# A change to a kernel

A Trainium2 kernel in Tile. Each change is traced through the code before it is run; then its result is given, and at the end why.

## The inputs

From the reference program:

~~~python
D_MODEL = 1024
BATCH = 1
SEQ = 512
DEPTH = 1
GRID_W = 64
N_Q_HEADS = 16
N_KV_HEADS = 4
HEAD_DIM = 64
ROPE_THETA = 10000.0
Q_BLOCK = 128
SSD_EXPAND = 2
D_INNER = SSD_EXPAND * D_MODEL
SSD_HEAD_DIM = 64
N_SSD_HEADS = D_INNER // SSD_HEAD_DIM
N_SSD_GROUPS = 4
D_STATE = 128
D_CONV = 5
CHUNK = 128
D_FF = 4 * D_MODEL
EPS = 1e-6
ATTN_Q_DIM = N_Q_HEADS * HEAD_DIM
ATTN_KV_DIM = N_KV_HEADS * HEAD_DIM
CONV_DIM = D_INNER + 2 * N_SSD_GROUPS * D_STATE
D_IN_PROJ = ATTN_Q_DIM + 2 * ATTN_KV_DIM + CONV_DIM + D_INNER + 2 * N_SSD_HEADS + 2 * D_MODEL
DEPTH_2 = 2
N_A = max(1, DEPTH_2 // 2)
N_B = DEPTH_2 - N_A
D_RNN = 1280
RNN_BLOCKS = 10
RNN_BW = D_RNN // RNN_BLOCKS
CONV_WIDTH = 4
LRU_C = 8.0
N_HEADS = 8
QK_NOPE = 128
QK_ROPE = 64
V_DIM = 128
KV_RANK = 256
Q_RANK = 384
ATTN_SCALE = (QK_NOPE + QK_ROPE) ** -0.5
_drawn_inputs = setup_inputs
def setup_inputs(seed=0):
    out = dict(first_inputs(seed))
    for name, value in second_inputs(seed + 1).items():
        if name != "x":
            out[name + "_2"] = value
    return out
def setup_inputs(seed=0):
    import zlib
    import numpy as np
    out = dict(_drawn_inputs(seed))
    spreads = {}
    factors = {'norm1_w': 8.0,
     'norm2_w': 5.822,
     'q_norm_w': 8.0,
     'k_norm_w': 8.0,
     'conv_b': 8.0,
     'ssd_D': 8.0,
     'ssd_norm_w': 8.0,
     'norm_a_2': 4.027,
     'b_rg_2': 8.0,
     'b_ig_2': 8.0,
     'norm_kv_2': 8.0,
     'kv_norm_2': 8.0,
     'norm_b_2': 8.0,
     'q_norm_2': 8.0,
     'final_norm_2': 2.839}
    for name, (base, spread) in spreads.items():
        noise = np.random.default_rng([zlib.crc32(name.encode()), seed]).standard_normal(out[name].shape)
        drawn = base * np.exp(spread * noise) if base else spread * noise
        out[name] = __import__('jax').numpy.asarray(drawn.astype(out[name].dtype))
    for name, factor in factors.items():
        out[name] = (out[name] * factor).astype(out[name].dtype)
    return out
~~~

## The kernel

This version passes the check below. Parts that the changes do not touch are left out, as marked.

~~~python
from contextlib import ExitStack, contextmanager
import concourse.bass as bass
import concourse.tile as tile
from concourse import mybir
F32 = mybir.dt.float32
F32R = mybir.dt.float32r
AF = mybir.ActivationFunctionType
ALU = mybir.AluOpType
AX = mybir.AxisListType
PSUM = bass.MemoryType.PSUM
T = 512
NT = 4
EPS = 1e-6
SCALE_B = (128 + 64) ** -0.5
NEG = -1.0e30
FIRST = [4, 5, 0, 1]
NSSD = 18
NF = 14
NATT = 11
NMLP = 34
NRG = 34
NMLA = 40
NW = 4
MODA = [1, 4]
ATT = ["qg q q qg q q q q".split(), "q qg q q qg q q q".split(), "q qg q q qg q q q".split(), "g - - g - - g -".split()]
Q0 = 2
CORE = "S0 S1 M0 S2 S3 M1 S4 S5 M2 M3 Y0 M4 M5 Y1 M6 M7 Y2 Y3"
NC = 18
LO = {"start": 4, "ssd": 4, "attn": 4, "merge": 4, "mlp": 4, "rglru": 4, "mla_in": 4, "mla": 4}
ENG = {"ew": "gpsimd", "ssq": "gpsimd", "st": "gpsimd", "yo": "gpsimd", "sq": "gpsimd", "res": "gpsimd", "norm": "gpsimd",
       "norm2": "gpsimd", "a2": "gpsimd", "accS": "gpsimd", "hsplit": "gpsimd"}
FB = [32, 0]
def r32(ap):
    return ap.bitcast(F32)
class Build:
    def __init__(self, tc, ctx, a, out, dbg=None):
        self.tc, self.nc, self.a, self.out, self.dbg = tc, tc.nc, a, out, dbg or {}
        enter = ctx.enter_context
        self.mm = enter(tc.tile_pool(name="mm", bufs=4, space=PSUM))
        self.px = enter(tc.tile_pool(name="px", bufs=4, space=PSUM))
        self.n = 0
        self.stack = []
        self.lo_n = 0
        self.lo_pool = 4
        self.tag = "t"
    @contextmanager
    def phase(self, nt=0, nbig=0, side="left", nw=0, nf=0):
        i = self.nm("p")
        with ExitStack() as st:
            def pool(n, bufs):
                return st.enter_context(self.tc.tile_pool(name=n + i, bufs=bufs, side=side, reuse_waits="tile"))
            p = {"sm": pool("sm", 2), "c": pool("c", 1)}
            if nt:
                p["t"] = pool("t", nt)
            if nf:
                p["f"] = pool("f", nf)
            if nbig:
                p["big"] = pool("big", nbig)
            if nw:
                p["wr"], p["wh"], p["wl"] = [pool(x, nw) for x in ("wr", "wh", "wl")]
            self.stack.append(p)
            yield
            self.stack.remove(p)
    def e(self, k):
        return getattr(self.nc, ENG[k])
    @contextmanager
    def fills(self):
        self.tag = "f"
        yield
        self.tag = "t"
    def pool(self, k):
        return next(p[k] for p in reversed(self.stack) if k in p)
    def nm(self, s):
        self.n += 1
        return f"{s}{self.n}"
    def c(self, shape, name, dt=F32, pool=None):
        return (pool or self.pool("c")).tile(shape, dt, name=name, tag=name)
    def t(self, name="t", dt=F32, shape=(128, 512)):
        return self.pool(self.tag).tile(list(shape), dt, tag="t", name=self.nm(name))
    def big(self, name, dt=F32):
        return self.pool("big").tile([128, 8, 512], dt, tag="big", name=self.nm(name))
    def ps(self, shape=(128, 512), name="px"):
        return self.px.tile(list(shape), F32, tag="px", name=self.nm(name))
    def pm(self, shape=(128, 512), name="pm"):
        return self.mm.tile(list(shape), F32, tag="mm", name=self.nm(name))
    def small(self, shape, tag, dt=F32, bufs=2):
        return self.pool("sm").tile(list(shape), dt, tag=tag, name=self.nm(tag), bufs=bufs)
    def dump(self, name, ap):
        if name in self.dbg:
            self.nc.sync.dma_start(out=self.dbg[name], in_=ap)
    def weight(self, ap):
# ... lines 92 to 95 left out
        raw = self.pool("wr").tile([128, 1024], F32, tag="wr", name=self.nm("wr"))
        hi = self.pool("wh").tile([128, 1024], F32R, tag="wh", name=self.nm("wh"))
        lo = self.pool("wl").tile([128, 1024], F32R, tag="wl", name=self.nm("wl"))
        v = [x[:, :n].rearrange("p (k m) -> p k m", k=ap.shape[1]) for x in (raw, hi, lo)]
        nc.sync.dma_start(out=v[0], in_=ap)
        nc.scalar.copy(out=hi[:, :n], in_=raw[:, :n])
        self.lo_n += 1
        eng = nc.gpsimd if (self.lo_n * self.lo_pool) % 12 < self.lo_pool else nc.vector
        eng.tensor_tensor(out=lo[:, :n], in0=raw[:, :n], in1=r32(hi[:, :n]), op=ALU.subtract)
        return v[1], v[2]
    def split(self, hi, lo, src, eng=None):
        self.nc.scalar.copy(out=hi, in_=src)
        (eng or self.nc.vector).tensor_tensor(out=lo, in0=src, in1=r32(hi), op=ALU.subtract)
    def mm3(self, out, lh, ll, rh, rl, start, stop):
        m = self.nc.tensor.matmul
        m(out, lhsT=lh, rhs=rh, start=start, stop=False)
        m(out, lhsT=lh, rhs=rl, start=False, stop=False)
        m(out, lhsT=ll, rhs=rh, start=False, stop=stop)
    def gemm_cm(self, blocks, rhs, evac, halves=0, kouter=0):
        m = 0
        while m < len(blocks):
            n = min(halves or kouter, len(blocks)) if m == 0 and (halves or kouter) else 1
            pss = [self.pm() for _ in range(n)]
            ws = []
            for i in range(n):
                w = []
                for ap in blocks[m + i]:
                    wh, wl = self.weight(ap)
                    w += [(wh[:, kk], wl[:, kk]) for kk in range(ap.shape[1])]
                ws.append(w)
            kt = len(ws[0])
            cuts = [(0, 256), (256, 512)] if n > 1 and halves else [(0, 512)]
            ks = [[k] for k in range(kt)] if n > 1 and kouter else [range(kt)]
            for c0, c1 in cuts:
                for kr in ks:
                    for i in range(n):
                        for k in kr:
                            rh, rl = rhs(k)
                            self.mm3(pss[i][:, c0:c1], ws[i][k][0], ws[i][k][1], rh[:, c0:c1], rl[:, c0:c1],
                                     k == 0, k == kt - 1)
            for i in range(n):
                evac(m + i, pss[i])
            m += n
    def gemm_tm(self, blocks, lhs, evac, n, touter=False):
        for b, blk in enumerate(blocks):
            hold = touter and b == len(blocks) - 1
            pss = [self.pm() for _ in range(NT)]
            tot = sum(ap.shape[1] for ap in blk)
            ks = []
            for ap in blk:
                ws = self.weight(ap)
                ks.append([(len(ks), ws, kk) for kk in range(ap.shape[1])])
            k0 = [sum(ap.shape[1] for ap in blk[:i]) for i in range(len(blk))]
            order = [(t, i) for t in range(NT) for i in range(len(blk))] if hold else \
                [(t, i) for i in range(len(blk)) for t in range(NT)]
            for t, i in order:
                for _, (wh, wl), kk in ks[i]:
                    k = k0[i] + kk
                    lh, ll = lhs(k)
                    s = slice(t * 128, t * 128 + 128)
                    self.mm3(pss[t][:, :n], lh[:, s], ll[:, s], wh[:, kk], wl[:, kk], k == 0, k == tot - 1)
                if i == len(blk) - 1:
                    evac(b, t, pss[t][:, :n])
    def rstd(self, ss, d, tag, out=None):
        g = self.nc.gpsimd
        r = self.small(list(ss.shape), tag) if out is None else out
        g.tensor_scalar(out=r, in0=ss, scalar1=1.0 / d, scalar2=EPS, op0=ALU.mult, op1=ALU.add)
        g.tensor_tensor(out=r, in0=r, in1=self.mhalf.to_broadcast(list(ss.shape)) if len(ss.shape) == 2 else
                        self.mhalf.unsqueeze(2).to_broadcast(list(ss.shape)), op=ALU.pow)
        return r
    def setup(self):
        nc, a = self.nc, self.a
        self.eps = self.c([128, 1], "eps")
        nc.vector.memset(self.eps, EPS)
        self.mhalf = self.c([128, 1], "mhalf")
        nc.vector.memset(self.mhalf, -0.5)
        self.ident = self.c([128, 128], "ident")
        nc.sync.dma_start(out=self.ident, in_=a["k_ident"])
    def load(self, name, shape, src=None, eng=None, pool=None):
        x = self.c(shape, name + "_s", pool=pool)
        (eng or self.nc.sync).dma_start(out=x, in_=self.a[name] if src is None else src)
        return x
    def mod_tiles(self, js):
        nc = self.nc
        for j in js:
            w = self.pool("wr").tile([128, 1024], F32, tag="wr", name=self.nm("wada"))
            nc.sync.dma_start(out=w, in_=self.a["w_ada"][j])
            nc.vector.scalar_tensor_tensor(out=w, in0=w, scalar=1.0, in1=self.cs, op0=ALU.mult,
                                           op1=ALU.mult, accum_out=self.modc[:, j:j + 1])
# ... lines 185 to 214 left out
    def stats(self, name):
        return [self.stack[0]["c"].tile([128, NT], F32, name=f"{name}{i}", tag=f"{name}{i}") for i in range(3)]
# ... lines 217 to 231 left out
    def mod_setup(self):
        self.modc = self.c([128, 48], "modc")
        self.bada = self.load("b_ada", [128, 48])
        self.n1 = self.load("norm1_w", [128, 8])
        self.n2 = self.load("norm2_w", [128, 8])
    def silu_c(self):
        nc, a = self.nc, self.a
        c, th = [self.pool("wr").tile([128, 1024], F32, tag="wr", name=self.nm("c"))[0:1] for _ in range(2)]
# ... lines 240 to 248 left out
    def mod_cols(self, j0, n):
        s = slice(j0, j0 + n)
        self.nc.vector.tensor_tensor(out=self.modc[:, s], in0=self.modc[:, s], in1=self.bada[:, s], op=ALU.add)
# ... lines 252 to 291 left out
    def h(self, k):
        return self.hh[:, k], self.hl[:, k]
# ... lines 294 to 322 left out
        def evac(m, ps):
            x = self.t("dtx")
            nc.scalar.copy(out=x[0:64], in_=ps[0:64])
            p = self.ps((128, 4, 64))
            for c in range(4):
                nc.tensor.transpose(out=p[:, c], in_=x[0:64, c * 128:c * 128 + 128], identity=self.ident[0:64, 0:64])
            dr = self.t("dtr", shape=(128, 4, 64))
            nc.vector.tensor_tensor(out=dr, in0=p, in1=self.dtb.unsqueeze(1).to_broadcast([128, 4, 64]), op=ALU.add)
            dt = tk1[:, :, 64:128]
            self.softplus(dt, dr, [self.t("sp", shape=(128, 4, 64)) for _ in range(3)])
            av = self.t("av", shape=(128, 4, 64))
            nc.vector.scalar_tensor_tensor(out=av, in0=dt, scalar=-1.0,
                                           in1=self.aexp.unsqueeze(1).to_broadcast([128, 4, 64]), op0=ALU.mult,
                                           op1=ALU.mult)
            p = self.ps((128, 4, 64))
            nc.tensor.matmul(p[:, :, 0:32], lhsT=self.tri[:, 0], rhs=av[:, :, 0:32], start=True, stop=True)
            nc.tensor.matmul(p[:, :, 32:64], lhsT=self.strict, rhs=av[:, :, 32:64], start=True, stop=True)
            tot = self.ps((128, 4, 64))
            nc.tensor.matmul(tot, lhsT=self.ones, rhs=av, start=True, stop=True)
            cs = tk1[:, :, 0:64]
            nc.scalar.copy(out=cs, in_=p)
            st = self.t("cst", F32R, (128, 4, 128))
            self.split(st[:, :, 0:64], st[:, :, 64:128], cs)
            p = self.ps()
            for c in range(4):
                nc.tensor.transpose(out=p[:, c * 128:c * 128 + 128], in_=r32(st[:, c]), identity=self.ident)
            nc.scalar.copy(out=self.csb, in_=p)
            nc.scalar.activation(out=self.dcy, in_=tot, func=AF.Exp)
            nc.vector.tensor_tensor(out=tk2[:, :, 0:32], in0=tot[:, :, 0:32], in1=cs[:, :, 0:32], op=ALU.subtract)
            nc.vector.tensor_copy(out=tk2[:, :, 32:96].rearrange("p c (d h) -> p c d h", d=2),
                                  in_=cs.rearrange("p c (d h) -> p c d h", d=2)[:, :, ::-1])
            nc.vector.tensor_tensor(out=tk2[:, :, 96:128], in0=tot[:, :, 32:64], in1=cs[:, :, 32:64],
                                    op=ALU.subtract)
            nc.scalar.activation(out=tk2, in_=tk2, func=AF.Exp)
            nc.vector.tensor_tensor(out=tk2[:, :, 0:64], in0=tk2[:, :, 0:64], in1=dt, op=ALU.mult)
        wh, wl = self.weight(a["w_dt"][0])
# ... lines 359 to 363 left out
    def taps(self, ps, w, b, offs):
        nc = self.nc
        acc = self.t("acc")
        c = offs.index(0)
        nc.scalar.activation(out=acc, in_=ps, func=AF.Identity, scale=w[:, c:c + 1], bias=b)
        for j, o in enumerate(offs):
            if o:
                lo, hi = max(0, -o), min(T, T - o)
                nc.vector.scalar_tensor_tensor(out=acc[:, lo:hi], in0=ps[:, lo + o:hi + o], scalar=w[:, j:j + 1],
                                               in1=acc[:, lo:hi], op0=ALU.mult, op1=ALU.add)
        return acc
    def conv(self, m, ps):
        nc = self.nc
        acc = self.taps(ps, self.convw[:, m], self.convb[:, m:m + 1], [-2, -1, 0, 1, 2])
        th = self.t("th")
        nc.scalar.activation(out=th, in_=acc, func=AF.Tanh)
        nc.vector.scalar_tensor_tensor(out=th, in0=th, scalar=1.0, in1=acc, op0=ALU.add, op1=ALU.mult)
        return th
    def xbc(self, g, i):
        m = g * 4 + i if i < 4 else 16 + g + 4 * (i - 4)
        def evac(_, ps):
            self.xb[g][i] = self.conv(m, ps)
        self.gemm_cm([[self.a["w_xbc"][m]]], self.h, evac)
    def z(self, g, j):
        nc = self.nc
        def evac(m, ps):
            th = self.t("zt")
            nc.scalar.activation(out=th, in_=ps, func=AF.Tanh, scale=0.5)
            nc.vector.scalar_tensor_tensor(out=th, in0=th, scalar=1.0, in1=ps, op0=ALU.add, op1=ALU.mult)
            self.zt[g, j] = th
        self.gemm_cm([[self.a["w_z"][g * 4 + j]]], self.h, evac)
    def ssd_out(self, g, mp):
        nc = self.nc
        wh, wl = self.weight(self.a["w_ssd_out"][g * 4 + mp])
# ... lines 398 to 407 left out
    def ssd_core(self, g):
        nc = self.nc
        xsT, BT, CT = self.xb[g][:4], self.xb[g][4], self.xb[g][5]
        xtm = self.pool("sm").tile([128, 4, 512], F32, tag="xtm", name=self.nm("xtm"), bufs=1)
# ... lines 412 to 431 left out
        yoff = self.pool("sm").tile([128, 4, 512], F32, tag="yoff", name=self.nm("yoff"), bufs=1)
        def hb(ap):
            return ap.unsqueeze(2).to_broadcast([128, 8, 64])
        def v8(ap):
            return ap.rearrange("p (h d) -> p h d", h=8)
# ... lines 437 to 516 left out
    def ssd(self, first):
# ... lines 518 to 529 left out
        self.qk = {}
# ... lines 531 to 553 left out
        for mp in range(4):
# ... lines 555 to 557 left out
            self.ssd_out(3, mp)
        with self.fills():
            for _ in q0:
                pass
        R = self.R = self.c([128, 512], "R", pool=self.stack[-2]["c"])
        p = self.ps()
        nc.tensor.matmul(p, lhsT=self.ones, rhs=self.ssacc, start=True, stop=True)
        nc.scalar.activation(out=R, in_=p, func=AF.Sqrt, scale=1.0 / 2048, bias=self.eps)
        nc.vector.reciprocal(out=R, in_=R)
    def gate_ssd(self, m):
        nc, acc = self.nc, self.accS
        gt = []
        self.gate_tile(8 + m, gt)
        self.e("accS").tensor_tensor(out=acc[:, m], in0=acc[:, m], in1=self.R, op=ALU.mult)
        nc.vector.scalar_tensor_tensor(out=acc[:, m], in0=gt[0], scalar=1.0, in1=acc[:, m], op0=ALU.add, op1=ALU.mult)
    def gate_tile(self, m, out, t=None):
        th = (t or self.t)("gt")
        self.gemm_cm([[self.a["w_gate"][m]]], self.h,
                     lambda i, ps: self.nc.scalar.activation(out=th, in_=ps, func=AF.Tanh, scale=0.5))
        out.append(th)
    def softmax_tile(self, p, n, half=False):
        nc = self.nc
        nmax = self.small([128, 1], "nmax", bufs=4)
        nc.vector.tensor_reduce(out=nmax, in_=p, axis=AX.X, op=ALU.max, negate=True)
        e = self.t("pr")
        s = self.small([128, 1], "psum", bufs=4)
        nc.scalar.activation(out=e[:, :n], in_=p, func=AF.Exp, bias=nmax, accum_out=s)
        nc.vector.reciprocal(out=s, in_=s)
        if half:
            self.e("norm2").tensor_scalar(out=e[:, :n], in0=e[:, :n], scalar1=s, scalar2=0.5, op0=ALU.mult, op1=ALU.mult)
        else:
            self.e("norm").tensor_scalar(out=e[:, :n], in0=e[:, :n], scalar1=s, scalar2=1.0, op0=ALU.mult, op1=ALU.mult)
        return e
    def attn_tables(self, pool):
# ... lines 592 to 595 left out
        for nme in ("q", "k"):
            w = self.c([128, 2, 64], nme + "nw")
            nc.sync.dma_start(out=w, in_=a[nme + "_norm_w"].unsqueeze(0).to_broadcast([128, 2, 64]))
            A = self.c([128, 4, 64], nme + "A", pool=pool)
            B = self.c([128, 4, 64], nme + "B", pool=pool)
# ... lines 601 to 605 left out
    def qkv(self, g):
        nc, a = self.nc, self.a
        qkv = self.pool("sm").tile([128, 4, 384], F32, tag="qkv", name=self.nm("qkv"), bufs=1)
        self.gemm_tm([[a["w_qkv"][g, i] for i in range(4)]], self.h,
                     lambda b, t, ps: nc.scalar.copy(out=qkv[:, t], in_=ps), 384)
        yield
        ss = self.small([128, 4, 5], "ss5")
        for t in range(NT):
            sq = self.small([128, 320], "sq", bufs=1)
            nc.scalar.activation(out=sq, in_=qkv[:, t, 0:320], func=AF.Square)
            nc.vector.tensor_reduce(out=ss[:, t], in_=sq.rearrange("p (h d) -> p h d", h=5), axis=AX.X, op=ALU.add)
        rs = self.rstd(ss, 64, "rs5")
        vv = self.t("v", F32R, (128, 4, 128))
        self.split(vv[:, :, 0:64], vv[:, :, 64:128], qkv[:, :, 320:384])
        for t in range(NT):
            xq = qkv[:, t, 0:320].rearrange("p (h d) -> p h d", h=5)
            nc.vector.tensor_tensor(out=xq, in0=xq, in1=rs[:, t].unsqueeze(2).to_broadcast([128, 5, 64]),
                                    op=ALU.mult)
        yield
        def stack(st):
            p = self.ps()
            for t in range(NT):
                nc.tensor.transpose(out=p[:, t * 128:t * 128 + 128], in_=r32(st[:, t]), identity=self.ident)
            q = self.t("stk", F32R)
            nc.scalar.copy(out=q, in_=p)
            return q
        stk, kst = [], []
        for h in (4, 0, 1, 2, 3):
            A, B = self.tab["k" if h == 4 else "q"]
            m1 = self.small([128, 4, 64], "m1", bufs=2)
            m2 = self.small([128, 4, 64], "m2", bufs=2)
            x = qkv[:, :, h * 64:h * 64 + 64]
            x5 = x.rearrange("p t (f r e) -> p t f r e", f=2, r=2)
            B5 = B.rearrange("p t (f r e) -> p t f r e", f=2, r=2)
            o5 = m2.rearrange("p t (f r e) -> p t f r e", f=2, r=2)
            nc.vector.tensor_tensor(out=m1, in0=x, in1=A, op=ALU.mult)
            for r in range(2):
                nc.vector.tensor_tensor(out=o5[:, :, :, r], in0=x5[:, :, :, 1 - r], in1=B5[:, :, :, r], op=ALU.mult)
            nc.vector.tensor_tensor(out=m1, in0=m1, in1=m2, op=ALU.add)
            st = self.t("st", F32R, (128, 4, 128))
            if h < 4:
                self.split(st[:, :, 0:64], st[:, :, 64:128], m1)
                stk.append(stack(st))
            else:
                sl = self.t("st", F32R, (128, 4, 128))
                self.split(st[:, :, 0:64], sl[:, :, 0:64], m1)
                for x in (st, sl):
                    nc.scalar.copy(out=x[:, :, 64:128], in_=r32(x[:, :, 0:64]))
                    kst.append(stack(x))
            yield
        self.qk[g] = (stk, kst, vv)
    def heads(self, g):
        nc = self.nc
        stk, (kh, kl), vv = self.qk.pop(g)
        def scores(h):
            pr = []
            for t in range(NT):
                p = self.ps()
                s = slice(t * 128, t * 128 + 128)
                nc.tensor.matmul(p, lhsT=stk[h][:, s], rhs=kh, start=True, stop=False)
                nc.tensor.matmul(p, lhsT=stk[h][:, s], rhs=kl, start=False, stop=True)
                pr.append(self.softmax_tile(p, 512))
            return pr
        nxt = scores(0)
        yield
        for h in range(4):
            pr = nxt
            if h < 3:
                nxt = scores(h + 1)
                yield
            po = self.ps()
            for kt in range(4):
                p = self.ps()
                for t in range(NT):
                    nc.tensor.transpose(out=p[:, t * 128:t * 128 + 128], in_=pr[t][:, kt * 128:kt * 128 + 128],
                                        identity=self.ident)
                ph, pl = self.t("ph", F32R), self.t("pl", F32R)
                self.split(ph, pl, p)
                nc.tensor.matmul(po, lhsT=vv[:, kt], rhs=ph, start=kt == 0, stop=False)
                nc.tensor.matmul(po, lhsT=vv[:, kt], rhs=pl, start=False, stop=kt == 3)
            if h % 2 == 0:
                of = self.t("of")
            d = slice(64 * (h % 2), 64 * (h % 2) + 64)
            e = slice(64 * (1 - h % 2), 64 * (1 - h % 2) + 64)
            nc.scalar.copy(out=of[d], in_=po[e])
            nc.vector.tensor_tensor(out=of[d], in0=of[d], in1=po[d], op=ALU.add)
            if h % 2 == 1:
                m = g * 2 + h // 2
                self.split(self.oh[:, m], self.ol[:, m], of)
            yield
    def attention(self):
        jobs = [lambda m=m: self.gate_ssd(m) for m in range(8)]
        for g in range(4):
            nxt = self.qkv(g + 1) if g < 3 else iter(())
            for k, _ in enumerate(self.heads(g)):
                with self.fills():
                    if k in MODA:
                        self.mod_tiles([32 + g * 2 + MODA.index(k)])
                    for x in ATT[g][k]:
                        if x == "q":
                            next(nxt, None)
                        elif x == "g" and jobs:
                            jobs.pop(0)()
            with self.fills():
                for _ in nxt:
                    pass
        for f in jobs:
            f()
    def merge(self):
        nc, a = self.nc, self.a
        oh, ol, acc, mh, ml = self.oh, self.ol, self.accS, self.mh, self.ml
        for m in range(8):
            gt = []
            self.gate_tile(m, gt)
            th = gt[0]
            def evac(i, ps):
                nc.vector.scalar_tensor_tensor(out=th, in0=th, scalar=1.0, in1=ps, op0=ALU.add, op1=ALU.mult)
                nc.vector.tensor_tensor(out=th, in0=th, in1=acc[:, m], op=ALU.add)
                self.split(mh[:, m], ml[:, m], th)
            self.gemm_cm([[a["w_attn_out"][m]]], lambda k: (oh[:, k], ol[:, k]), evac)
            self.mod_tiles([40 + m])
    def gate_rows(self, j, s):
        nc, a = self.nc, self.a
        g = self.gb[j]
        if True:
            for half in range(2):
                p = self.ps()
                for k in range(4):
                    nc.tensor.matmul(p[:, k * 128:k * 128 + 128],
                                     lhsT=self.modc[:, j + half * 4 + k:j + half * 4 + k + 1].to_broadcast([128, 128]),
                                     rhs=self.ident, start=True, stop=True)
                nc.scalar.activation(out=g[:, half * 512:half * 512 + 512], in_=p, func=AF.Copy, scale=s)
    def residual_setup(self):
        nc, a = self.nc, self.a
        xb = self.big("x")
        xv = xb.rearrange("p a b -> p (a b)").rearrange("p (t d) -> p t d", t=NT)
        for t in range(NT):
            nc.sync.dma_start(out=xv[:, t], in_=a["x"][t])
        self.xv = xv
    def resid(self, gate, b, t, ps, st=None):
        nc = self.nc
        x = self.xv[:, t, b * 512:b * 512 + 512]
        if gate is not None:
            tmp = self.t("rt")
            nc.vector.tensor_tensor(out=tmp, in0=ps, in1=gate[:, b * 512:b * 512 + 512], op=ALU.mult)
            (nc.vector if st else self.e("res")).tensor_tensor(out=x, in0=x, in1=tmp, op=ALU.add)
        else:
            nc.vector.tensor_tensor(out=x, in0=x, in1=ps, op=ALU.add)
        if st:
            self.half_stats(st, x, b, t)
    def out_proj(self):
        a, mh, ml = self.a, self.mh, self.ml
        self.r2 = self.stats("r2")
        self.gemm_tm([[a["w_o"][b, i] for i in range(4)] for b in range(2)], lambda k: (mh[:, k], ml[:, k]),
                     lambda b, t, ps: self.resid(self.gb[16], b, t, ps, self.r2), 512, touter=True)
        self.dump("x1", self.xv)
    def mlp(self):
        nc, a, xv = self.nc, self.a, self.xv
        self.r3 = self.stats("r3")
        g2 = self.c([128, 8], "g2")
        nc.vector.scalar_tensor_tensor(out=g2, in0=self.modc[:, 32:40], scalar=1.0, in1=self.n2,
                                       op0=ALU.add, op1=ALU.mult)
        hh, hl = self.big("h2", F32R), self.big("h2", F32R)
        self.transpose_norm(lambda t: xv[:, t], self.r2, [(g2, self.modc[:, 24:32], hh, hl)])
        for ch in range(4):
            rt = []
            def evac(m, ps):
                r = self.t("r")
                nc.scalar.activation(out=r, in_=ps, func=AF.Relu)
                self.e("sq").tensor_tensor(out=r, in0=r, in1=r, op=ALU.mult)
                hi, lo = self.t("rh", F32R), self.t("rl", F32R)
                self.split(hi, lo, r)
                rt.append((hi, lo))
            self.gemm_cm([[a["w_mlp1"][ch * 8 + m]] for m in range(8)], lambda k: (hh[:, k], hl[:, k]), evac,
                         halves=4 if ch == 0 else 0)
            self.gemm_tm([[a["w_mlp2"][ch, b, i] for i in range(4)] for b in range(2)], lambda k: rt[k],
                         lambda b, t, ps: self.resid(self.gb[40], b, t, ps, self.r3 if ch == 3 else None), 512,
                         touter=ch == 3)
        self.dump("x2", xv)
    def rglru(self):
        nc, a = self.nc, self.a
        xv = self.xv
        self.r4 = self.stats("r4")
        na = self.load("norm_a", [128, 8])
        hh, hl = self.big("ha", F32R), self.big("ha", F32R)
        self.transpose_norm(lambda t: xv[:, t], self.r3, [(na, None, hh, hl)])
# ... lines 792 to 796 left out
        for b in (br, bi):
            nc.vector.tensor_scalar(out=b, in0=b, scalar1=0.5, scalar2=None, op0=ALU.mult)
        sp = self.c([128, 10], "sp")
        nc.vector.tensor_scalar(out=lam, in0=lam, scalar1=-1.0, scalar2=None, op0=ALU.mult)
        self.softplus(sp, lam, [self.small([128, 10], "spt", bufs=3) for _ in range(3)])
        spp = self.c([128, 10], "spp")
        spn = self.c([128, 10], "spn")
        nc.vector.tensor_scalar(out=spp, in0=sp, scalar1=4.0, scalar2=None, op0=ALU.mult)
        nc.vector.tensor_scalar(out=spn, in0=sp, scalar1=-4.0, scalar2=None, op0=ALU.mult)
        rhs = lambda k: (hh[:, k], hl[:, k])
        yT = []
        xbs, sgs = {}, {}
        def xin(i, ps):
            xbs[i] = self.taps(ps, cw[:, i], cb[:, i:i + 1], [-3, -2, -1, 0])
        def gin(i, ps):
            sgs[i] = s = self.t("sg")
            nc.scalar.activation(out=s, in_=ps, func=AF.Tanh, scale=0.5)
            nc.vector.scalar_tensor_tensor(out=s, in0=s, scalar=1.0, in1=ps, op0=ALU.add, op1=ALU.mult)
        def product(jobs, halves=0):
            self.gemm_cm([[a["w_in_a"][i + 10 * (f is gin)]] for f, i in jobs], rhs,
                         lambda m, ps: jobs[m][0](jobs[m][1], ps), halves=halves)
        product([(xin, 0), (xin, 1), (gin, 0), (gin, 1)], halves=4)
        for i0 in range(0, 10, 5):
            av, vv, ib = [], [], []
            v5 = self.pool("sm").tile([128, 5, 512], F32, tag="v5", name=self.nm("v5"), bufs=1)
            for i in range(i0, i0 + 5):
                col = lambda x: x[:, i:i + 1]
                if i >= 2:
                    product([(xin, i)])
                xb = xbs.pop(i)
                wg = self.small([128, 2, 128], "wg")
                nc.sync.dma_start(out=wg, in_=a["w_gates"][i])
                pr, pi = self.ps(), self.ps()
                nc.tensor.matmul(pr, lhsT=wg[:, 0], rhs=xb, start=True, stop=True)
                nc.tensor.matmul(pi, lhsT=wg[:, 1], rhs=xb, start=True, stop=True)
                th, ti, ty = self.t("thr"), self.t("thi"), self.t("ty")
                nc.scalar.activation(out=th, in_=pr, func=AF.Tanh, scale=0.5, bias=col(br))
                nc.scalar.activation(out=ti, in_=pi, func=AF.Tanh, scale=0.5, bias=col(bi))
                nc.scalar.activation(out=ty, in_=th, func=AF.Tanh, scale=col(spp), bias=col(spp))
                nc.scalar.activation(out=th, in_=th, func=AF.Exp, scale=col(spn), bias=col(spn))
                nc.vector.scalar_tensor_tensor(out=ti, in0=ti, scalar=1.0, in1=xb, op0=ALU.add, op1=ALU.mult)
                self.e("a2").tensor_tensor(out=xb, in0=th, in1=th, op=ALU.mult)
                nc.vector.scalar_tensor_tensor(out=v5[:, i - i0], in0=xb, scalar=1.0, in1=ty, op0=ALU.add, op1=ALU.mult)
                av.append(th)
                vv.append(v5[:, i - i0])
                ib.append(ti)
                if i >= 2:
                    product([(gin, i)])
            nc.scalar.activation(out=v5, in_=v5, func=AF.Sqrt, scale=1.0 / 16.0)
            for j in range(5):
                nc.vector.tensor_tensor(out=vv[j], in0=vv[j], in1=ib[j], op=ALU.mult)
                nc.vector.tensor_tensor_scan(out=vv[j], data0=av[j], data1=vv[j], initial=0.0, op0=ALU.mult, op1=ALU.add)
                nc.vector.tensor_tensor(out=vv[j], in0=vv[j], in1=sgs.pop(i0 + j), op=ALU.mult)
                hi, lo = self.t("yh", F32R), self.t("yl", F32R)
                self.split(hi, lo, vv[j])
                yT.append((hi, lo))
        self.gemm_tm([[a["w_out_a"][b, i] for i in range(5)] for b in range(2)], lambda k: yT[k],
                     lambda b, t, ps: self.resid(None, b, t, ps, self.r4), 512, touter=True)
        self.dump("x3", self.xv)
    def rope(self, dst_hi, dst_lo, src, cos, sin, nh):
        nc = self.nc
        cb = cos.unsqueeze(1).to_broadcast([128, nh, 32])
        sb = sin.unsqueeze(1).to_broadcast([128, nh, 32])
        m1 = self.t("rp", shape=(128, nh, 64))
        m2 = self.t("rp", shape=(128, nh, 64))
        x1, x2 = src[:, :, 0:32], src[:, :, 32:64]
        nc.vector.tensor_tensor(out=m1[:, :, 0:32], in0=x1, in1=cb, op=ALU.mult)
        nc.vector.tensor_tensor(out=m1[:, :, 32:64], in0=x2, in1=cb, op=ALU.mult)
        nc.vector.tensor_tensor(out=m2[:, :, 0:32], in0=x2, in1=sb, op=ALU.mult)
        nc.vector.tensor_tensor(out=m2[:, :, 32:64], in0=x1, in1=sb, op=ALU.mult)
        nc.vector.tensor_tensor(out=m1[:, :, 0:32], in0=m1[:, :, 0:32], in1=m2[:, :, 0:32], op=ALU.subtract)
        nc.vector.tensor_tensor(out=m1[:, :, 32:64], in0=m1[:, :, 32:64], in1=m2[:, :, 32:64], op=ALU.add)
        self.split(dst_hi, dst_lo, m1)
    def mla_in(self):
        nc, a = self.nc, self.a
        xv = self.xv
        keep = self.stack[-2]["t"]
        def kt(name):
            return keep.tile([128, 512], F32R, tag="t", name=self.nm(name))
        nkv = self.load("norm_kv", [128, 8])
        nb = self.load("norm_b", [128, 8])
        kvn = self.load("kv_norm", [128, 2])
        qn = self.load("q_norm", [128, 3])
        cos = self.load("k_cos2", [128, 4, 32])
        sin = self.load("k_sin2", [128, 4, 32])
        kh, kl = self.big("hk", F32R), self.big("hk", F32R)
        bh, bl = self.big("hb", F32R), self.big("hb", F32R)
        self.transpose_norm(lambda t: xv[:, t], self.r4,
                            [(nkv, None, kh, kl), (nb, None, bh, bl)])
        ck = self.c([128, 4, 320], "ck")
        self.gemm_tm([[a["w_dkv"][i] for i in range(4)]], lambda k: (kh[:, k], kl[:, k]),
                     lambda b, t, ps: nc.scalar.copy(out=ck[:, t], in_=ps), 320)
        cq = self.c([128, 4, 384], "cq")
        self.gemm_tm([[a["w_dq"][i] for i in range(4)]], lambda k: (bh[:, k], bl[:, k]),
                     lambda b, t, ps: nc.scalar.copy(out=cq[:, t], in_=ps), 384)
        def low_norm(src, d, gam, nme):
# ... lines 893 to 901 left out
            for k in range(d // 128):
# ... lines 903 to 907 left out
                nc.scalar.activation(out=f, in_=p, func=AF.Identity, scale=gam[:, k:k + 1])
                hi, lo = kt(nme), kt(nme)
                self.split(hi, lo, f)
                res.append((hi, lo))
            return res
        krs = [self.t("krs", F32R, (128, 4, 128)) for _ in range(2)]
        for t in range(NT):
            hi, lo = [x[:, t, 0:64].unsqueeze(1) for x in krs]
            self.rope(hi, lo, ck[:, t, 256:320].unsqueeze(1), cos[:, t], sin[:, t], 1)
        self.kr = []
        for x in krs:
# ... lines 919 to 926 left out
        self.cqT = low_norm(cq, 384, qn, "cqT")
        self.sgs = []
        def gevac(m, ps):
            sg = keep.tile([128, 512], F32, tag="t", name=self.nm("sg"))
            nc.scalar.activation(out=sg, in_=ps, func=AF.Tanh, scale=0.5)
            nc.vector.scalar_tensor_tensor(out=sg, in0=sg, scalar=1.0, in1=ps, op0=ALU.add, op1=ALU.mult)
            self.sgs.append(sg)
        self.gemm_cm([[a["w_gb"][h]] for h in range(8)], lambda k: (bh[:, k], bl[:, k]), gevac)
    def mla(self):
        nc, a, xv, ckT, cqT, kr = self.nc, self.a, self.xv, self.ckT, self.cqT, self.kr
        cosq = self.load("k_cos2", [128, 4, 32])
# ... lines 938 to 944 left out
        def qevac(b, t, ps):
            st = [self.t("qrst", F32R, (128, 4, 128)) for _ in range(2)]
            for i in range(2):
                self.rope(st[i][:, :, 0:64], st[i][:, :, 64:128],
                          ps[:, i * 256:i * 256 + 256].rearrange("p (h d) -> p h d", h=4), cosq[:, t], sinq[:, t], 4)
            qrt.append(st)
# ... lines 951 to 961 left out
        def values(i):
            vt = vts[i] = []
            def vevac(b, t, ps):
                v = self.t("v", F32R, (128, 2, 256))
                self.split(v[:, 0], v[:, 1], ps)
                vt.append(v)
            self.gemm_tm([[a["w_uv"][i]]], lambda k: ckT[k], vevac, 256)
        def prep(h):
            kn = [self.t("kn", F32R), self.t("kn", F32R)]
            self.gemm_cm([[a["w_uk"][h]]], lambda k: ckT[k], lambda m, ps: self.split(kn[0], kn[1], ps))
            qp = [self.t("qp", F32R), self.t("qp", F32R)]
            def qs(m, ps):
                nc.scalar.activation(out=qp[0], in_=ps, func=AF.Identity, scale=SCALE_B)
                nc.vector.scalar_tensor_tensor(out=qp[1], in0=ps, scalar=SCALE_B, in1=r32(qp[0]), op0=ALU.mult,
                                               op1=ALU.subtract)
            self.gemm_cm([[a["w_uqn"][h]]], lambda k: cqT[k], qs)
            qks[h] = (kn, qp)
        def scores(h):
            (kn, qp), qr = qks.pop(h), qrs[h]
            pr = prs[h] = []
            for t in range(NT):
                n = 128 * (t + 1)
                s = slice(t * 128, n)
                p = self.ps()
                self.mm3(p[:, :n], qp[0][:, s], qp[1][:, s], kn[0][:, :n], kn[1][:, :n], True, False)
                for i in range(2):
                    nc.tensor.matmul(p[:, :n], lhsT=qr[:, s], rhs=kr[i][:, :n], start=False, stop=i == 1)
                nc.vector.tensor_tensor(out=p[:, s], in0=p[:, s], in1=mask, op=ALU.add)
                pr.append(self.softmax_tile(p[:, :n], n, half=True))
        def mix(h):
            pr, vt = prs.pop(h), vts[h // 2]
            po = self.ps()
            for kt in range(4):
                p = self.ps()
                n0 = kt * 128
                for t in range(kt, NT):
                    nc.tensor.transpose(out=p[:, t * 128:t * 128 + 128], in_=pr[t][:, n0:n0 + 128],
                                        identity=self.ident)
                ph, pl = self.t("ph", F32R), self.t("pl", F32R)
                self.split(ph[:, n0:], pl[:, n0:], p[:, n0:])
                hs = slice(h % 2 * 128, h % 2 * 128 + 128)
                self.mm3(po[:, n0:], vt[kt][:, 0, hs], vt[kt][:, 1, hs], ph[:, n0:], pl[:, n0:], kt == 0, kt == 3)
            y = self.t("y")
            nc.vector.tensor_tensor(out=y, in0=self.sgs[h], in1=po, op=ALU.mult)
            yh, yl = self.t("yh", F32R), self.t("yl", F32R)
            self.split(yh, yl, y)
            ys.append((yh, yl))
        prep(0)
        prep(1)
        scores(0)
        values(0)
        for h in range(8):
            if h < 6:
                prep(h + 2)
            if h < 7:
                scores(h + 1)
            if h % 2 == 1 and h < 7:
                values(h // 2 + 1)
            mix(h)
        r5 = self.stats("r5")
        def resid(b, t, ps):
            self.resid(None, b, t, ps, r5)
            if b == 1:
                for i in range(2):
                    s = slice(i * 512, i * 512 + 512)
                    o = self.t("o")
                    nc.vector.scalar_tensor_tensor(out=o, in0=xv[:, t, s], scalar=r5[2][:, t:t + 1], in1=fb[:, s],
                                                   op0=ALU.mult, op1=ALU.mult)
                    nc.sync.dma_start(out=self.out[t * 128:t * 128 + 128, s], in_=o)
        self.gemm_tm([[a["w_out_b"][b, i] for i in range(4)] for b in range(2)], lambda k: ys[k], resid, 512, touter=True)
def emit(tc, a, out, dbg=None, stages=("b1", "b2")):
    with ExitStack() as ctx:
        b = Build(tc, ctx, a, out, dbg)
        tail = ctx.enter_context(ExitStack())
        with b.phase(), ExitStack() as inner:
            b.setup()
            if "b1" in stages:
                b.mod_setup()
                with ExitStack() as A:
                    A.enter_context(b.phase(nbig=3))
                    b.cs = b.c([128, 1024], "cs")
                    big = lambda n, p=b.pool("big"): p.tile([128, 8, 512], F32R, tag="big", name=b.nm(n))
                    b.hh, b.hl, b.accS = b.big("hh", F32R), b.big("hl", F32R), b.big("accS")
                    with b.phase(nt=9, nbig=1, nw=4):
                        b.lo_pool = LO["start"]
                        b.silu_c()
                        first = b.norm1()
                    A.enter_context(b.phase(nw=3, nf=NF))
                    with b.phase(nt=NSSD):
                        b.lo_pool = LO["ssd"]
                        b.ssd_setup()
                        b.ssd(first)
                    O = A.enter_context(ExitStack())
                    O.enter_context(b.phase(nbig=2))
                    b.oh, b.ol = b.big("oh", F32R), b.big("ol", F32R)
                    with b.phase(nt=NATT):
                        b.lo_pool = LO["attn"]
                        b.attention()
                    tail.enter_context(b.phase(nbig=1, side="right"))
                    b.lo_pool = LO["merge"]
                    b.residual_setup()
                    G = ExitStack()
                    G.enter_context(b.phase(nt=3, side="right"))
                    b.gb = {j: b.c([128, 1024], f"gb{j}") for j in (16, 40)}
                    b.mh, b.ml = big("mh"), big("ml")
                    with b.fills():
                        b.merge()
                    b.mod_cols(16, 32)
                    b.gate_rows(16, 0.5)
                    b.gate_rows(40, 1.0)
                    b.out_proj()
                inner.enter_context(b.phase(nw=NW))
                with b.phase(nt=NMLP, nbig=2):
                    b.lo_pool = LO["mlp"]
                    b.mlp()
                G.close()
            else:
                inner.enter_context(b.phase(nw=NW))
                tail.enter_context(b.phase(nbig=1, side="right"))
                xb = b.big("x")
                b.xv = xb.rearrange("p a b -> p (a b)").rearrange("p (t d) -> p t d", t=NT)
                b.r3 = b.stats("r3")
                for t in range(NT):
                    b.nc.sync.dma_start(out=b.xv[:, t], in_=a["x"][t])
                    with b.phase():
                        for i in range(2):
                            b.half_stats(b.r3, b.xv[:, t, i * 512:i * 512 + 512], i, t)
            if "b2" in stages:
                with b.phase(nt=NRG):
                    with b.phase(nbig=2):
                        b.lo_pool = LO["rglru"]
                        b.rglru()
                with b.phase(nt=20):
                    with b.phase(nbig=4, nt=4):
                        b.lo_pool = LO["mla_in"]
                        b.mla_in()
                    with b.phase(nt=NMLA):
                        b.lo_pool = LO["mla"]
                        b.mla()
def pack(i):
    import numpy as np
    f = np.float32
    i = {k: np.asarray(v) for k, v in i.items()}
    o = {}
    def cm(w):
        k, m = w.shape
        return w.reshape(k // 128, 128, m // 128, 128).transpose(2, 1, 0, 3)
    def tm(w, nb, kt):
        k, n = w.shape
        return w.reshape(k // 128 // kt, kt, 128, n // nb, nb).transpose(3, 0, 2, 1, 4)
    def col(v):
        return v.reshape(-1, 128).T
    o["x"] = i["x"].reshape(4, 128, 1024)
    o["c"] = i["c"].reshape(1, 1024)
# ... lines 1116 to 1119 left out
    q, k, v = w[:, 0:1024], w[:, 1024:1280], w[:, 1280:1536]
    o["w_qkv"] = np.stack([tm(np.concatenate([q[:, g * 256:g * 256 + 256], k[:, g * 64:g * 64 + 64],
                                              v[:, g * 64:g * 64 + 64]], 1), 384, 2)[0] for g in range(4)])
    o["w_xbc"] = cm(w[:, 1536:4608])
# ... lines 1124 to 1127 left out
    for n in ("q", "k"):
        nw = i[n + "_norm_w"][0]
        o[n + "_norm_w"] = np.stack([nw, nw[sw]])
    cw = i["conv_w"][0]
    o["conv_w"] = cw.reshape(5, 24, 128).transpose(2, 1, 0)
# ... lines 1133 to 1141 left out
    o["w_mlp1"] = cm(i["w_mlp1"][0])
    o["w_mlp2"] = np.stack([tm(i["w_mlp2"][0][n * 1024:n * 1024 + 1024], 512, 2) for n in range(4)])
    o["norm_a"] = col(i["norm_a_2"][0])
    o["w_in_a"] = cm(i["w_in_a_2"][0])
    o["conv_w_2"] = i["conv_w_2"][0].reshape(4, 10, 128).transpose(2, 1, 0)
    o["conv_b_2"] = col(i["conv_b_2"][0])
    o["w_gates"] = np.stack([i["w_rg_2"][0], i["w_ig_2"][0]], 2)
    for n in ("b_rg", "b_ig", "lru_lambda"):
        o[n] = col(i[n + "_2"][0])
# ... lines 1151 to 1166 left out
    s, l = np.arange(128)[:, None], np.arange(128)[None]
    o["k_tri"] = np.stack([s <= l, s >= l], 1).astype(f)
    o["k_mask"] = np.where(l <= s, f(0), f(NEG)).astype(f)
    sel = np.zeros((128, 64), f)
# ... lines 1171 to 1182 left out
    def tok(x):
        return x.astype(f).reshape(4, 128, -1).transpose(1, 0, 2)
# ... lines 1185 to 1187 left out
def kernel(**inputs):
    import concourse.bacc as bacc
    from concourse.bass_utils import run_bass_kernel_spmd
    arrays = pack(inputs)
    nc = bacc.Bacc("TRN2", target_bir_lowering=False, num_devices=1)
    a = {k: nc.dram_tensor("in_" + k, list(v.shape), mybir.dt.from_np(v.dtype), kind="ExternalInput").ap()
         for k, v in arrays.items()}
    out = nc.dram_tensor("out_x", [512, 1024], F32, kind="ExternalOutput").ap()
    with tile.TileContext(nc) as tc:
        emit(tc, a, out)
    r = run_bass_kernel_spmd(nc, [{"in_" + k: v for k, v in arrays.items()}], core_ids=[0])
    return r.results[0]["out_x"].reshape(1, 512, 1024)
~~~

## The check

Each version is built for the chip and then run in the instruction-level simulator with its race detector on. The run must end, and the outputs must be finite and agree with the reference within bounds. A version can fail by a data race, a semaphore race, a deadlock, NaN or inf, wrong values, a read of memory that it has not written, or a refusal by the build. The simulator fills memory that was never written with NaN and refuses most reads of bytes that still belong to an earlier tile. Tile gives a tile its slot at its first write; tiles of one tag take their slots in the order in which the code first writes them, while other ready work may be reordered; a deadlock over slots is found when the kernel is built. The race detector takes semaphore waits and drains, with what follows from them, as order. Queue order serves between TensorE's matmuls and transposes, except in the row-tile case below; on another engine it does not order a compute instruction's write after an earlier compute instruction's read, whatever the distance. It also counts as data races, when nothing orders them, two engines on one PSUM bank and 32-partition quadrant, reads included; two matmuls from different row tiles of one tiling mode into one bank and quadrant; and two Pool instructions in which different Q7 cores both read or both write the same 16 partitions, the cores being counted from each operand's start partition. A wait on an engine's compute instruction covers its earlier compute instructions. Most reads of SBUF or PSUM bytes last written under another tensor's name are refused, padding included.

## Change 1, to the kernel above

~~~diff
--- before.py
+++ after.py
@@ -14,15 +14,15 @@
 SCALE_B = (128 + 64) ** -0.5
 NEG = -1.0e30
 FIRST = [4, 5, 0, 1]
-NSSD = 18
-NF = 14
-NATT = 11
-NMLP = 34
-NRG = 34
+NSSD = 17
+NF = 16
+NATT = 14
+NMLP = 10
+NF2 = 24
+NRG = 16
 NMLA = 40
 NW = 4
-MODA = [1, 4]
-ATT = ["qg q q qg q q q q".split(), "q qg q q qg q q q".split(), "q qg q q qg q q q".split(), "g - - g - - g -".split()]
+ATT = ["qm q q q qm q qg g".split(), "qm q q q qm q qg g".split(), "qm q q q qm q qg g".split(), "gm - g - -m - - -".split()]
 Q0 = 2
 CORE = "S0 S1 M0 S2 S3 M1 S4 S5 M2 M3 Y0 M4 M5 Y1 M6 M7 Y2 Y3"
 NC = 18
@@ -654,25 +654,20 @@
                     kst.append(stack(x))
             yield
         self.qk[g] = (stk, kst, vv)
-    def heads(self, g):
-        nc = self.nc
-        stk, (kh, kl), vv = self.qk.pop(g)
+    def attention(self):
+        nc = self.nc
         def scores(h):
+            stk, (kh, kl), vv = self.qk[h // 4]
             pr = []
             for t in range(NT):
                 p = self.ps()
                 s = slice(t * 128, t * 128 + 128)
-                nc.tensor.matmul(p, lhsT=stk[h][:, s], rhs=kh, start=True, stop=False)
-                nc.tensor.matmul(p, lhsT=stk[h][:, s], rhs=kl, start=False, stop=True)
+                nc.tensor.matmul(p, lhsT=stk[h % 4][:, s], rhs=kh, start=True, stop=False)
+                nc.tensor.matmul(p, lhsT=stk[h % 4][:, s], rhs=kl, start=False, stop=True)
                 pr.append(self.softmax_tile(p, 512))
             return pr
-        nxt = scores(0)
-        yield
-        for h in range(4):
-            pr = nxt
-            if h < 3:
-                nxt = scores(h + 1)
-                yield
+        def mix(h, pr):
+            vv = self.qk[h // 4][2]
             po = self.ps()
             for kt in range(4):
                 p = self.ps()
@@ -684,33 +679,39 @@
                 nc.tensor.matmul(po, lhsT=vv[:, kt], rhs=ph, start=kt == 0, stop=False)
                 nc.tensor.matmul(po, lhsT=vv[:, kt], rhs=pl, start=False, stop=kt == 3)
             if h % 2 == 0:
-                of = self.t("of")
+                self.of = self.t("of")
+            of = self.of
             d = slice(64 * (h % 2), 64 * (h % 2) + 64)
             e = slice(64 * (1 - h % 2), 64 * (1 - h % 2) + 64)
             nc.scalar.copy(out=of[d], in_=po[e])
             nc.vector.tensor_tensor(out=of[d], in0=of[d], in1=po[d], op=ALU.add)
             if h % 2 == 1:
-                m = g * 2 + h // 2
-                self.split(self.oh[:, m], self.ol[:, m], of)
-            yield
-    def attention(self):
-        jobs = [lambda m=m: self.gate_ssd(m) for m in range(8)]
-        for g in range(4):
-            nxt = self.qkv(g + 1) if g < 3 else iter(())
-            for k, _ in enumerate(self.heads(g)):
-                with self.fills():
-                    if k in MODA:
-                        self.mod_tiles([32 + g * 2 + MODA.index(k)])
-                    for x in ATT[g][k]:
-                        if x == "q":
-                            next(nxt, None)
-                        elif x == "g" and jobs:
-                            jobs.pop(0)()
+                self.split(self.oh[:, h // 2], self.ol[:, h // 2], of)
+        gates = [lambda m=m: self.gate_ssd(m) for m in range(8)]
+        mods = list(range(32, 40))
+        def fill(what):
             with self.fills():
-                for _ in nxt:
-                    pass
-        for f in jobs:
-            f()
+                for x in what:
+                    if x == "q":
+                        next(nxt, None)
+                    elif x == "g" and gates:
+                        gates.pop(0)()
+                    elif x == "m":
+                        self.mod_tiles([mods.pop(0)])
+        pr = scores(0)
+        for h in range(16):
+            g, i = divmod(h, 4)
+            if i == 0:
+                nxt = self.qkv(g + 1) if g < 3 else iter(())
+            last = pr
+            if i == 3:
+                fill("q" * 8)
+            if h < 15:
+                pr = scores(h + 1)
+            fill(ATT[g][2 * i])
+            mix(h, last)
+            fill(ATT[g][2 * i + 1])
+        fill("g" * 8)
     def merge(self):
         nc, a = self.nc, self.a
         oh, ol, acc, mh, ml = self.oh, self.ol, self.accS, self.mh, self.ml
@@ -770,10 +771,11 @@
         for ch in range(4):
             rt = []
             def evac(m, ps):
-                r = self.t("r")
+                with self.fills():
+                    r = self.t("r")
+                    hi, lo = self.t("rh", F32R), self.t("rl", F32R)
                 nc.scalar.activation(out=r, in_=ps, func=AF.Relu)
                 self.e("sq").tensor_tensor(out=r, in0=r, in1=r, op=ALU.mult)
-                hi, lo = self.t("rh", F32R), self.t("rl", F32R)
                 self.split(hi, lo, r)
                 rt.append((hi, lo))
             self.gemm_cm([[a["w_mlp1"][ch * 8 + m]] for m in range(8)], lambda k: (hh[:, k], hl[:, k]), evac,
@@ -809,7 +811,8 @@
         def xin(i, ps):
             xbs[i] = self.taps(ps, cw[:, i], cb[:, i:i + 1], [-3, -2, -1, 0])
         def gin(i, ps):
-            sgs[i] = s = self.t("sg")
+            with self.fills():
+                sgs[i] = s = self.t("sg")
             nc.scalar.activation(out=s, in_=ps, func=AF.Tanh, scale=0.5)
             nc.vector.scalar_tensor_tensor(out=s, in0=s, scalar=1.0, in1=ps, op0=ALU.add, op1=ALU.mult)
         def product(jobs, halves=0):
@@ -847,7 +850,8 @@
                 nc.vector.tensor_tensor(out=vv[j], in0=vv[j], in1=ib[j], op=ALU.mult)
                 nc.vector.tensor_tensor_scan(out=vv[j], data0=av[j], data1=vv[j], initial=0.0, op0=ALU.mult, op1=ALU.add)
                 nc.vector.tensor_tensor(out=vv[j], in0=vv[j], in1=sgs.pop(i0 + j), op=ALU.mult)
-                hi, lo = self.t("yh", F32R), self.t("yl", F32R)
+                with self.fills():
+                    hi, lo = self.t("yh", F32R), self.t("yl", F32R)
                 self.split(hi, lo, vv[j])
                 yT.append((hi, lo))
         self.gemm_tm([[a["w_out_a"][b, i] for i in range(5)] for b in range(2)], lambda k: yT[k],
@@ -870,7 +874,7 @@
     def mla_in(self):
         nc, a = self.nc, self.a
         xv = self.xv
-        keep = self.stack[-2]["t"]
+        keep = self.pool("f")
         def kt(name):
             return keep.tile([128, 512], F32R, tag="t", name=self.nm(name))
         nkv = self.load("norm_kv", [128, 8])
@@ -1070,13 +1074,13 @@
                     b.gate_rows(16, 0.5)
                     b.gate_rows(40, 1.0)
                     b.out_proj()
-                inner.enter_context(b.phase(nw=NW))
+                inner.enter_context(b.phase(nw=NW, nf=NF2))
                 with b.phase(nt=NMLP, nbig=2):
                     b.lo_pool = LO["mlp"]
                     b.mlp()
                 G.close()
             else:
-                inner.enter_context(b.phase(nw=NW))
+                inner.enter_context(b.phase(nw=NW, nf=NF2))
                 tail.enter_context(b.phase(nbig=1, side="right"))
                 xb = b.big("x")
                 b.xv = xb.rearrange("p a b -> p (a b)").rearrange("p (t d) -> p t d", t=NT)
@@ -1091,13 +1095,12 @@
                     with b.phase(nbig=2):
                         b.lo_pool = LO["rglru"]
                         b.rglru()
-                with b.phase(nt=20):
-                    with b.phase(nbig=4, nt=4):
-                        b.lo_pool = LO["mla_in"]
-                        b.mla_in()
-                    with b.phase(nt=NMLA):
-                        b.lo_pool = LO["mla"]
-                        b.mla()
+                with b.phase(nbig=4, nt=4):
+                    b.lo_pool = LO["mla_in"]
+                    b.mla_in()
+                with b.phase(nt=NMLA):
+                    b.lo_pool = LO["mla"]
+                    b.mla()
 def pack(i):
     import numpy as np
     f = np.float32
~~~

### Trace

1. Hunks in order.
   - Constants: NSSD 18 to 17, NF 14 to 16, NATT 11 to 14, NMLP 34 to 10, NF2 = 24 new, NRG 34 to 16. MODA is dropped and ATT becomes four rows of eight strings.
   - `heads` is folded into `attention`: `scores(h)` and `mix(h, pr)` over h = 0..15, `self.qk[h // 4]` is indexed, `self.of` is kept, and `fill` replaces the enumeration.
   - `mlp` evac: r, rh, rl come from pool f.
   - `rglru`: sg, yh and yl come from f.
   - `mla_in`: `keep = self.pool("f")`.
   - `emit`: the inner phase gains `nf=NF2`, and the outer `phase(nt=20)` is gone.

2. Does each ATT row have the length and counts it needs? `"qm q q q qm q qg g"` splits into 8 and `"gm - g - -m - - -"` into 8, so indices 2*i and 2*i+1 up to 7 exist. "g" appears twice per row, 8 in all, which matches `for m in range(8)`. "m" appears twice per row, 8 in all, which matches `range(32, 40)`, so `mods.pop(0)` never meets an empty list. `modc` columns 32..39 are all filled before `mod_cols(16, 32)`.

3. Is `self.qk[g + 1]` set before `scores` reads it? The generator yields after the gemm, after the norm, and after each of five heads; the eighth `next` runs `self.qk[g] = ...`. For g = 0: h=0 advances two, h=1 two, h=2 two, and h=3 runs `fill("q" * 8)` before `scores(4)`, which finishes it. `nxt` is assigned at i == 0, before any `fill`, and the closure sees it. At g = 3 it is `iter(())`, and `next(nxt, None)` is harmless. At h = 15 `scores` is skipped and `last` holds head 15. `self.qk[0]` comes from `q0` in `ssd` (partly left out). Order holds.

4. Do the results go to the same place? Old m was `g * 2 + h // 2` with local h; the new `h // 2` with h = 4g + i gives 2g + i//2, the same. `stk[h % 4]` is the local head. `self.of` is set at even h and read at h+1, with nothing assigning it between. `vv` comes from `self.qk[h // 4][2]`, the third of the tuple. For h = 3, group 1 exists but h // 4 = 0, so the old values are used.

5. Pool f in attention, 16 slots. A group keeps vv, two kst and four stk: 7. While group 0 is live, group 1 adds vv at h=0, then st, sl and two kst at h=1: 7+1+4 = 12. The next st and stk, after `mix(1)`, make 7+3+2 = 12 with the earlier st tiles gone. `scores(3)` is written before stk1, so the old kh, kl and stk need nothing later; only the old vv waits for `mix(3)`. Even counting all seven old ones, 7+7+1 st = 15. The gate tile follows `scores(4)`, when at most old vv + 7 + 1 remain. Every count fits in program order. Since a tag's tiles are first written in that order, the earliest unfinished instruction always finds a slot. No cycle.

6. Does keeping `self.qk` entries hold slots? A release depends on a tile's traced accessors. `self.xb[g][i]` likewise keeps 24 references against 14 slots in the passing code, so references do not pin slots.

7. Pool t in attention, 14. At `mix(h)`: pr(h) 4, pr(h+1) 4, `of` 1, ph and pl 2 = 11, and the second pair makes 13. Fits. PSUM px of 4: `scores` finishes its p tiles before po, and `mix` needs po plus one p. The mm tag needs 4 for `qkv`, one for a gate. Fits.

8. Space in attention grows by 10 KiB, so in bytes per partition: three big 49152, cs 4096, wr/wh/wl 36864, f 32768, oh and ol 32768, t 28672 = 184320. Small tiles (qkv 6144, sq 1280, m1 and m2 4096, the rest about 640) give 196480. Tables of 4096, R 2048 and about 1400 outer make roughly 204000. The Trainium skill's SBUF page leaves about 208 KiB, so some 8.8 KB remain.

9. `ssd` phase: t drops one and f gains two, a net 2 KiB. Its full total cannot be formed from the printed lines. Whether 17 t slots suffice for it rests on `ssd`, `ssd_core` and the other parts left out; this stays unseen and is not guessed.

10. Merge: mh and ml reuse the hh and hl slots, so the splits hold until the last gate has read hh. Eight gate tiles then sit in f, of 16 now. Closed.

11. `mlp`: per chunk, 8 × (rh, rl) = 16 plus r. f has 24. On chunk 1 the first r waits at most for the chunk 0 `gemm_tm`, issued earlier. The first writes are r, then hi, then lo, matching the tile order. `fills` restores tag "t" on exit, and the evac is never called inside another `fills`. t of 10 serves `transpose_norm`, `rt` and perhaps `half_stats`: `transpose_norm` already runs under `nt=4` in `mla_in`, and residuals with statistics under `nt=3` in `out_proj`. Closed despite the hidden bodies. Space: 34 t tiles became 24 + 10, no growth.

12. `rglru` f: sg0..sg4 are five tiles. Each `sgs.pop(i0 + j)` multiply precedes yh and yl, so the first half ends with 10 y tiles. Then sg5..sg9 make 15; in the second half one sg leaves as two y arrive, ending at 20. Fits 24. t of 16: per half, th and ti for five channels are 10, plus xb and ty = 12; at i=0 it is xb0, xb1, th, ti, ty = 5. The second half's tiles wait only for the j loop written before, which takes no t tile now. Fits. Space: 16384 + 49152 + 49152 + 32768 + 32768 is 180224, plus v5 10240 and about 15 KB: below the limit.

13. `mla_in` keep: ckT 4, cqT 6, sgs 8 and, by the removed size of 20, two for kr (partly left out) = 20 of 24. yT's 20 tiles are released by `gemm_tm`, issued before. Tag "t" and the 2 KiB size match the f pool's. Lifetime: f belongs to `inner`, which outlives both phases, so `mla` reads living tiles. `self.stack[-2]` for keep is gone; whether hidden lines of `mla` index the stack is unseen.

14. Space there: x 16384, weights 49152, f 49152, four big 65536, t 8192, ck 5120, cq 6144, tables about 1150, outer 1400: about 202200, with hidden scratch on top. `mla`: 16384+49152+49152+81920 = 196608, fb and tables about 5630, outer and small 1800: about 204000, again with hidden scratch on top. Both are under 212992 by some 9 KB.

15. Engines and operands: no instruction gets a new engine or memory kind; tiles move between SBUF pools only, and Pool still touches no PSUM. Reuse waits come from Tile's tracking.

16. Weighing: no printed line yields a fault. The riskiest new access is `self.pool("f")` holding sgs and cqT across phases, closed by `inner.enter_context(b.phase(nw=NW, nf=NF2))` and the count of 20 against 24. Residual doubt lies in NSSD = 17 (slots or space in hidden code). The forecast is a pass.

Verdict before the run: it passes the check (chance of passing: 82 in 100).

### Result

The version passed the check.

## Why change 1 passed

A near version deadlocked:

~~~text
DeadlockException: Deadlock detected!
Tile thi2139_10978 (needed by I-10981, InstActivation from kernel.py::836) is waiting for a slot of tag 't' of pool 'tp2034' (bufs=14); all of that tag's slots are held by acc2134_10966, sg2083_10724, sg2084_10727, sg2113_10846, sg2129_10932, thi2090_10738, thi2096_10754, thi2107_10806, thi2123_10892, thr2089_10737, thr2095_10753, thr2106_10805, thr2122_10891, thr2138_10977.
Tile wg2194_11266 (needed by I-11267, InstDMACopy from kernel.py::830) is waiting for a slot of tag 'wg' of pool 'smp2035' (bufs=2); all of that tag's slots are held by wg2162_11094, wg2178_11180.
[cut]
~~~

From that version to this one:

~~~diff
--- before.py
+++ after.py
@@ -20,5 +20,5 @@
 NMLP = 10
 NF2 = 24
-NRG = 14
+NRG = 16
 NMLA = 40
 NW = 4
@@ -812,5 +812,6 @@
             xbs[i] = self.taps(ps, cw[:, i], cb[:, i:i + 1], [-3, -2, -1, 0])
         def gin(i, ps):
-            sgs[i] = s = self.t("sg")
+            with self.fills():
+                sgs[i] = s = self.t("sg")
             nc.scalar.activation(out=s, in_=ps, func=AF.Tanh, scale=0.5)
             nc.vector.scalar_tensor_tensor(out=s, in0=s, scalar=1.0, in1=ps, op0=ALU.add, op1=ALU.mult)
~~~

The place where the near version failed is `rglru`'s tag `t` pool. Within a half, every `th` and `ti` is stored in `av` and `ib` and read again only in the `for j in range(5)` loop, after all five channels. None can leave earlier.

The near version kept `sg` in that pool with 14 slots. Its message lists five `thr`, four `thi`, four `sg` and one `acc`: 14, with a fifth `thi` waiting. That is the first half at i=4. sg0 and sg1 come from the opening product, sg2 and sg3 from channels 2 and 3. The slots free only in work written later. `ty` would have followed, so this order needs 5+5+4+1+1 = 16. The `wg` wait is likely a consequence.

Here `with self.fills():` moves `sg` to pool `f`, leaving 5+5+1+1 = 12 against `NRG = 16`. By count either edit alone would fit, with `sg` left in `t` filling all 16; neither was run alone. Pool `f` peaks at 20 of 24: ten first-half `yh`/`yl` tiles, five `sg`, then two arrivals for each `sg` that leaves.

The deciding rule, slots in first-write order with a cycle found at build, comes from the stated check and the message. The near version yields no program, so nothing reaches a chip. The earlier kernel was protected by `NRG = 34`.

The trace in hindsight. The forecast was right. Step 12 decided it: th and ti "for five channels are 10, plus xb and ty = 12" against 16, and pool f "ending at 20" of 24; both recount.

Step 14 is false in "Both are under 212992 by some 9 KB": its own 202200 leaves about 10600 bytes, and only the 204000 total leaves about 9000, hidden scratch apart.

Steps 9, 11, 13 and 14 rested partly on left-out lines: the `ssd` slots, the bodies of `transpose_norm` and `half_stats`, the two kr tiles and any stack index in `mla`, and unseen scratch. The pass settles that NSSD = 17 suffices, that the pools fit and that the hidden code works with these sizes.

To carry over. When a pool shrinks or tiles move between pools, list at the last trip of the filling loop every tile whose last reader comes after that loop, add the temporaries, and compare with the slots of each pool.
